# A change to a kernel

A Trainium2 kernel in raw Bass for eight cores. Each change is traced through the code before it is run; then its result is given, and at the end why.

## The inputs

From the reference program:

~~~python
D_MODEL = 2048
BATCH = 1
SEQ = 256
DEPTH = 1
GRID_W = 64
NA_HEADS = 16
NA_HEAD_DIM = 64
NA_WIDTH = NA_HEADS * NA_HEAD_DIM
NA_WIN_R = 8
NA_WIN_C = 16
GLA_HEADS = 4
GLA_DK = D_MODEL // (2 * GLA_HEADS)
GLA_DV = D_MODEL // GLA_HEADS
GLA_K = GLA_HEADS * GLA_DK
GLA_V = GLA_HEADS * GLA_DV
GLA_GATE_RANK = 16
GLA_TAU = 16.0
GLA_CHUNK = 64
PEER_HEADS = 8
PEER_NKEYS = 128
PEER_N = PEER_NKEYS * PEER_NKEYS
PEER_DKEY = 256
PEER_TOPK = 16
PEER_BLOCK = 128
PLE_DIM = 256
LN_EPS = 1e-5
DEEPNORM_ALPHA = (2.0 * DEPTH) ** 0.25
DEEPNORM_BETA = (8.0 * DEPTH) ** -0.25
IN_SPLITS = (NA_WIDTH, NA_WIDTH, NA_WIDTH, GLA_K, GLA_K, GLA_V, GLA_V, GLA_GATE_RANK, GLA_GATE_RANK, D_MODEL, D_MODEL)
IN_WIDTH = sum(IN_SPLITS)
IN_SPLIT_POINTS = tuple(int(c) for c in np.cumsum(IN_SPLITS)[:-1])
kernel_name = 'hybrid_natten_gla_peer_encoder'
_drawn_inputs = setup_inputs
def setup_inputs(seed: int = 0) -> dict:
    key = jax.random.key(seed)
    ks = jax.random.split(key, 25)
    def nrm(k, shape, scale):
        return jax.random.normal(k, shape, jnp.float32) * scale
    L, D = DEPTH, D_MODEL
    return {
        'x': nrm(ks[0], (BATCH, SEQ, D), 1.0),
        'p': nrm(ks[1], (L, BATCH, SEQ, PLE_DIM), 1.0),
        'ln_emb_g': 1.0 + nrm(ks[2], (D,), 0.02),
        'ln_emb_b': nrm(ks[3], (D,), 0.02),
        'w_in': nrm(ks[4], (L, D, IN_WIDTH), D ** -0.5),
        'b_in': nrm(ks[5], (L, IN_WIDTH), 0.01),
        'na_rpb': nrm(ks[6], (L, NA_HEADS, 2 * NA_WIN_R - 1, 2 * NA_WIN_C - 1), 0.1),
        'gla_gk_up_f': nrm(ks[7], (L, GLA_GATE_RANK, GLA_K), GLA_GATE_RANK ** -0.5),
        'gla_gk_bias_f': nrm(ks[8], (L, GLA_K), 0.01),
        'gla_gk_up_b': nrm(ks[9], (L, GLA_GATE_RANK, GLA_K), GLA_GATE_RANK ** -0.5),
        'gla_gk_bias_b': nrm(ks[10], (L, GLA_K), 0.01),
        'gla_norm_g': 1.0 + nrm(ks[11], (L, GLA_DV), 0.02),
        'w_proj_a': nrm(ks[12], (L, NA_WIDTH, D), NA_WIDTH ** -0.5),
        'w_proj_b': nrm(ks[13], (L, GLA_V, D), GLA_V ** -0.5),
        'w_out': nrm(ks[14], (L, D, D), DEEPNORM_BETA * D ** -0.5),
        'ln_a_g': 1.0 + nrm(ks[15], (L, D), 0.02),
        'ln_a_b': nrm(ks[16], (L, D), 0.02),
        'peer_wq': nrm(ks[17], (L, D, PEER_HEADS * PEER_DKEY), D ** -0.5),
        'peer_sub_keys': nrm(ks[18], (L, PEER_HEADS, 2, PEER_NKEYS, PEER_DKEY // 2), (PEER_DKEY // 2) ** -0.5),
        'peer_u': nrm(ks[19], (L, PEER_N, D), D ** -0.5),
        'peer_v': nrm(ks[20], (L, PEER_N, D), DEEPNORM_BETA),
        'w_ple': nrm(ks[21], (L, PLE_DIM, D), DEEPNORM_BETA * PLE_DIM ** -0.5),
        'w_ple_gate': nrm(ks[22], (L, D, D), D ** -0.5),
        'ln_b_g': 1.0 + nrm(ks[23], (L, D), 0.02),
        'ln_b_b': nrm(ks[24], (L, D), 0.02),
    }
def setup_inputs(seed=0):
    import zlib
    import numpy as np
    out = dict(_drawn_inputs(seed))
    spreads = {}
    factors = {'b_in': 2.969,
     'na_rpb': 2.956,
     'gla_gk_bias_f': 8.0,
     'gla_gk_bias_b': 8.0,
     'gla_norm_g': 3.68,
     'ln_b_g': 2.88,
     'ln_b_b': 2.837}
    for name, (base, spread) in spreads.items():
        noise = np.random.default_rng([zlib.crc32(name.encode()), seed]).standard_normal(out[name].shape)
        drawn = base * np.exp(spread * noise) if base else spread * noise
        out[name] = jnp.asarray(drawn.astype(out[name].dtype))
    for name, factor in factors.items():
        out[name] = (out[name] * factor).astype(out[name].dtype)
    return out
~~~

## The kernel

This version passes the check below. Parts that the changes do not touch are left out, as marked.

~~~python
from contextlib import ExitStack
import concourse.bass as bass
from concourse import mybir
CORES = 8
P = 128
D = 2048
T = 256
OWN = T // CORES
KC = D // P
FOLD = P // OWN
FW = D // FOLD
BLOCKS = T // P
NA_HEADS, NA_DIM, GRID_W, WIN_R, WIN_C = 16, 64, 64, 8, 16
NA_W = NA_HEADS * NA_DIM
GLA_HEADS, DK, DV, RANK, TAU = 4, 256, 512, 16, 16.0
GLA_K = GLA_HEADS * DK
KB = GLA_K // P
PEER_HEADS, NKEYS, TOPK = 8, 128, 16
HP = 2 * PEER_HEADS
SLOTS = PEER_HEADS * TOPK * OWN // P
PLE = 256
EPS = 1e-5
ALPHA = 2.0 ** 0.25
LOWEST = -3.0e38
MASKED = -1.0e30
DECAY_W = T + OWN
NEAR = T // GRID_W * (OWN + WIN_C // 2)
FAR = NEAR - P
C_NQ, C_NK, C_NV = 0, NA_W, 2 * NA_W
C_GQ, C_GK = 3 * NA_W, 3 * NA_W + GLA_K
C_GV = C_GK + GLA_K
C_GG = C_GV + D
C_LR = C_GG + D
C_GA = C_LR + 2 * RANK
C_GB = C_GA + D
RING = 9
TILE = D
HEAVY = {"gk": T, "nk": NEAR, "nv": NEAR}
SHARE = {"gk": 9, "nk": 5, "nv": 5}
SPREAD = ("gq", "nq", "gg", "ga", "gb", "gv", "pb")
LATE = ("pa", "wo", "wq", "pg", "ple")
TILES_OF = {"gq": 8, "nq": 8, "gk": 8, "nk": 8, "nv": 8, "gg": KC, "ga": KC, "gb": KC, "gv": KC, "pa": NA_W // P,
            "pb": KC, "wo": KC, "wq": KC, "pg": KC, "ple": PLE // P}
LEAD, TRAIL = 10, 10
IN_COLS = {"gq": C_GQ, "nq": C_NQ, "gk": C_GK, "nk": C_NK, "nv": C_NV, "gg": C_GG, "ga": C_GA, "gb": C_GB, "gv": C_GV}
IN_AT = {m: sum(TILES_OF[n] for n in list(IN_COLS)[:i]) for i, m in enumerate(IN_COLS)}
def _stream():
    lights = [(m, k) for m in SPREAD for k in range(TILES_OF[m])]
    heavies = [(m, k) for m in HEAVY for k in range(TILES_OF[m])]
    order, done, share = [], 0, 0
    for m, k in heavies:
        upto = LEAD + share * (len(lights) - TRAIL - LEAD) // sum(SHARE[n] for n, _ in heavies)
        order += lights[done:upto] + [(m, k)]
        done, share = upto, share + SHARE[m]
    order += lights[done:] + [(m, k) for m in LATE for k in range(TILES_OF[m])]
    for at, tile in ((2, ("rank", 0)), (4, ("up", 0)), (8, ("up", 1))):
        order.insert(at, tile)
    return order
STREAM = _stream()
AT = {tile: n for n, tile in enumerate(STREAM)}
DONE = {m: AT[m, n - 1] + 1 for m, n in TILES_OF.items()}
GATHERS = len(STREAM)
LIGHT = SPREAD + LATE + ("y",)
LIGHT_AT = {m: n for n, m in enumerate(LIGHT)}
LIGHT_BANK = {m: 4 + n % 2 for n, m in enumerate(LIGHT)}
SHORT = ([f"decay{n}" for n in range(2 * KB)] +
         ["gq_t", "nq_t", "att", "emb_stat", "emb_gain", "emb_shift", "row_sums"] +
         [f"att_h{n}" for n in range(KC // 4)] +
         ["norm", "na_s0", "na_s1", "na_p0", "na_p1", "o_t", "na_out", "m_t", "a_sum", "a_var", "h2_t"] +
         [f"rows{n}" for n in range(FOLD)] +
         ["pq_t", "key_scores", "b_sum", "b_var"])
SHORT_AT = {name: n for n, name in enumerate(SHORT)}
FOLDED = ["emb_g", "emb_b", "a_g", "a_b", "b_g", "b_b", "norm", "gg", "ga", "gb", "gv", "q"]
K_IDENT = 0
K_GROUP = K_IDENT + P
K_SAME = K_GROUP + P
K_TOKEN = K_SAME + P
K_MASK = K_TOKEN + OWN
K_IOTA = K_MASK + 2 * BLOCKS * OWN
K_SUMS = K_IOTA + TOPK
K_COLS = K_SUMS + BLOCKS * 2 * DECAY_W
V_GAIN, V_SHIFT = 0, KC
V_GK = 2 * KC
V_NK = V_GK + KB
V_NV = V_NK + KB
V_RANK = V_NV + KB
V_COLS = V_RANK + 1
class Line:
    def __init__(self, eng, sem, nop=False):
        self.eng, self.sem, self.n, self.nop = eng, sem, 0, nop
    def step(self, ins):
        self.n += 1
        ins.then_inc(self.sem, 1)
        self.eng.wait_ge(self.sem, self.n)
        if self.nop:
            self.eng.nop(nofuse=True)
def encoder_layer(nc, x_in, x_fold, consts, vectors, folded, na_bias, w_in, w_rank, decay_up,
                  w_proj_a, w_proj_b, w_out, p_t, w_ple, peer_wq, keys, w_ple_gate, peer_u, peer_v, out):
    F32, U32 = mybir.dt.float32, mybir.dt.uint32
    ALU, ACT, AX = mybir.AluOpType, mybir.ActivationFunctionType, mybir.AxisListType
    with ExitStack() as ctx:
        def sb(name, cols, dt=F32):
            return ctx.enter_context(nc.sbuf_tensor(name, [P, cols], dt))
        def sem(name):
            return ctx.enter_context(nc.semaphore(name))
        ring = sb("weight_ring", RING * TILE)
        const = sb("constants", K_COLS)
        vec = sb("vector_table", V_COLS)
        fold = sb("folded_tables", 3 * FW)
        xn = sb("x_normed", BLOCKS * D)
        h_t = sb("h_features", KC * T)
        logs = sb("decay_logs", 2 * BLOCKS * GLA_K)
        decay = sb("decays", 2 * KB * DECAY_W)
        k_t = sb("keys_by_feature", KB * T)
        bias = sb("na_bias_table", 4 * NEAR)
        gq = sb("gla_q", DK)
        nq = sb("na_q", 256)
# ... lines 118 to 122 left out
        y_t = sb("na_out_t", KB * OWN)
# ... lines 124 to 145 left out
        small = sb("small", 32)
        hidden = sb("hidden", 3 * SLOTS)
        gate = sb("expert_gate", SLOTS)
        experts = sb("expert_index", SLOTS, U32)
        top_i = sb("top_index", 4 * TOPK, U32)
        pair_p = sb("pair_pos", 2 * TOPK, U32)
        ranks = sb("pair_ranks", 4 * TOPK, U32)
        logs_abs = decay[:, 0:2 * BLOCKS * GLA_K]
        att_h = decay[:, 0:KC * P]
        na_v = logs[:, 0:2 * NA_W]
        na_s = logs[:, 2 * NA_W:2 * NA_W + 4 * NEAR]
        na_pt = logs[:, 3 * NA_W:3 * NA_W + 8 * P]
        na_vt = k_t[:, 0:KB * NEAR]
        key_t = xn[:, 0:HP * NKEYS]
        rows = xn[:, D:2 * D]
        scores = h_t[:, 0:4 * NKEYS]
        score_rest = h_t[:, 512:1024]
        pairs = h_t[:, 1024:1536]
        pair_rest = h_t[:, 1536:2048]
        match = h_t[:, 2048:2560]
        top_v = h_t[:, 2560:2624]
        top_f = h_t[:, 2624:2688]
        pair_v = h_t[:, 2688:2720]
        ranks_f = h_t[:, 2720:2784]
        row_col = h_t[:, 2784:2848]
        gate_sum = h_t[:, 2848:2852]
        ps = ctx.enter_context(nc.psum_tensor("psum", [P, 8 * FW], F32))
        def bank(n, a=0, b=FW, p0=0, p1=P):
            return ps[p0:p1, n * FW + a:n * FW + b]
        ident = const[:, K_IDENT:K_IDENT + P]
        same = const[:, K_SAME:K_SAME + P]
# ... lines 177 to 179 left out
        def mask(d):
            a = K_MASK + d * BLOCKS * OWN
            m = const[:, a:a + BLOCKS * OWN].rearrange("p (j i) -> p j i", j=BLOCKS)
            return m.unsqueeze(2).to_broadcast([P, BLOCKS, GLA_HEADS, OWN])
        def decay_sums(tb, d):
            a = K_SUMS + (tb * 2 + d) * DECAY_W
            return const[:, a:a + DECAY_W]
        def folded_table(name, a=0, b=FW):
            n = FOLDED.index(name)
            return 32 * (n % 4), n // 4 * FW + a, n // 4 * FW + b
        def column(at):
            return vec[:, at:at + 1]
        def slot(pos, a=0, b=TILE, p0=0, p1=P):
            s = pos % RING * TILE
            return ring[p0:p1, s + a:s + b]
# ... lines 195 to 199 left out
        tile_used, hidden_done, rows_used = sem("tile_used"), sem("hidden_done"), sem("rows_used")
        consts_set = sem("consts_set")
        dve_line, act_line, top_line = sem("dve_line"), sem("act_line"), sem("top_line")
        emb_var, emb_std, emb_shift, own_stat_ready = (sem(n) for n in ("emb_var", "emb_std", "emb_shift", "own_stat_ready"))
        normed = [sem("normed_0"), sem("normed_1")]
        turned, feat_act, feat_dve = sem("x_turned"), sem("features_act"), sem("features_dve")
        rank_taken, z_min, z_abs = (sem(n) for n in ("rank_taken", "z_min", "z_abs"))
        log_done, logs_ready, decayed = sem("log_done"), sem("logs_ready"), sem("decayed")
        short_done = sem("short_done")
        short_taken = [sem("short_taken_6"), sem("short_taken_7")]
        light_taken = [sem("light_taken_4"), sem("light_taken_5")]
        heavy_act, heavy_dve = sem("all_tokens_taken_act"), sem("all_tokens_taken_dve")
        att_ready, sums_ready, shift_ready = sem("att_ready"), sem("row_sums_ready"), sem("att_shift_ready")
        gg_sig, a_sig, b_sig, rms_done = (sem(n) for n in ("gla_gate_sig", "sig_a_ready", "sig_b_ready", "rms_done"))
        na_max, na_exp, na_probs, na_v_turned, na_v_act, na_v_dve = (sem(n) for n in (
            "na_max", "na_exp", "na_probs", "na_v_turned", "na_v_act", "na_v_dve"))
        gains_done = sem("gains_done")
        merged, ln_square, h2_ready, out_ready = (sem(n) for n in (
            "merged", "ln_square", "h2_ready", "out_ready"))
        ple_sig, rest_ready, gates_shifted, gates_exp = (sem(n) for n in (
            "ple_sig", "residual2_ready", "gates_shifted", "gates_exp"))
        experts_ready, gelu_done, weights_ready = sem("experts_ready"), sem("gelu_done"), sem("expert_weights_ready")
        out_stored = sem("out_stored")
        def short_bank(name):
            return 6 + SHORT_AT[name] % 2
        def wait_short(eng, name):
            eng.wait_ge(short_done, SHORT_AT[name] + 1)
        def wait_short_taken(eng, name):
            n = SHORT_AT[name]
            eng.wait_ge(short_taken[n % 2], n // 2 + 1)
        def wait_light_taken(eng, m):
            n = LIGHT_AT[m]
            eng.wait_ge(light_taken[n % 2], n // 2 + 1)
        emitted = []
        def short_free(pe, name):
            n = SHORT_AT[name]
            emitted.append(name)
            assert len(emitted) == n + 1
            if n >= 2:
                pe.wait_ge(short_taken[n % 2], n // 2)
        block = ctx.enter_context(nc.Block())
        @block.sync
        def _(sp):
            def source(m, k):
                whole = {"pa": w_proj_a, "pb": w_proj_b, "wo": w_out, "wq": peer_wq, "pg": w_ple_gate, "ple": w_ple}
                if m in whole:
                    return slot(AT[m, k]), whole[m][k * P:(k + 1) * P, :]
                if m in IN_AT:
                    return slot(AT[m, k]), w_in[IN_AT[m] + k]
                if m == "rank":
                    return slot(AT[m, k], 0, KC * 64), w_rank
                return slot(AT[m, k], 0, GLA_K, 32 * k, 32 * (k + 1)), decay_up[k]
            sp.dma_start(const[:, 0:K_SAME], consts[:, 0:K_SAME]).then_inc(ident_landed, 16)
            sp.dma_start(vec[:], vectors).then_inc(ident_landed, 16)
            for tt in range(BLOCKS):
                for half in range(2):
# ... lines 256 to 258 left out
            for r in range(4):
                sp.dma_start(fold[32 * r:32 * r + FOLD, :], folded[r]).then_inc(fold_landed, 16)
            for pos, (m, k) in enumerate(STREAM):
                if (m, k) == ("up", 0):
                    sp.dma_start(const[:, K_SAME:K_COLS], consts[:, K_SAME:K_COLS]).then_inc(tables_landed, 16)
                if pos >= RING:
                    sp.wait_ge(tile_used, pos - RING + 1)
                dst, src = source(m, k)
                sp.dma_start(dst, src).then_inc(landed[pos % RING], 16)
            sp.wait_ge(out_ready, 1)
            sp.dma_start(out, tmp[:]).then_inc(out_stored, 16)
            sp.wait_ge(out_stored, 16)
        @block.gpsimd
        def _(pool):
            pool.wait_ge(tile_used, AT["gk", 0])
            pool.dma_start(h_own[:], x_fold).then_inc(own_landed, 16)
            pool.dma_start(bias[:], na_bias).then_inc(own_landed, 16)
# ... lines 276 to 279 left out
            for n in range(2 * SLOTS):
                if n < RING:
                    pool.wait_ge(tile_used, GATHERS + n - RING + 1)
                elif n < SLOTS + RING:
                    pool.wait_ge(hidden_done, n - RING + 1)
# ... lines 285 to 292 left out
        def _(pe):
            def mm(dst, lhs, rhs, start, stop):
                return pe.matmul(dst, lhs, rhs, start=start, stop=stop, skip_group_check=True)
            def spread(dst, name, a=0, b=FW, stop=True):
                p, a, b = folded_table(name, a, b)
                return mm(dst, group[p:p + FOLD, :], fold[p:p + FOLD, a:b], True, stop)
            def arrive(pos):
                pe.wait_ge(landed[pos % RING], 16 * (pos // RING + 1))
            pe.wait_ge(ident_landed, 32)
            for tt in range(BLOCKS):
# ... lines 303 to 312 left out
            def low_rank():
                arrive(AT["rank", 0])
                for k in range(KC):
                    ins = mm(bank(0, 0, T, 0, 64), slot(AT["rank", 0], k * 64, (k + 1) * 64), h_t[:, k * T:(k + 1) * T],
                             k == 0, k == KC - 1)
                ins.then_inc(tile_used, 1)
            def expand(d):
                if d == 0:
                    pe.wait_ge(rank_taken, 1)
                else:
                    pe.wait_ge(z_abs, 1)
                arrive(AT["up", d])
                r = slice(32 * d, 32 * d + RANK + 1)
                for tb in range(BLOCKS):
                    for n in range(2):
                        ins = mm(bank(2 * tb + n), rank_t[r, tb * P:(tb + 1) * P],
                                 slot(AT["up", d], n * FW, (n + 1) * FW, r.start, r.stop), True, True)
                ins.then_inc(tile_used, 1)
            def own_columns(c):
                return lambda k: h_t[:, k * T:k * T + OWN]
            def blocks_of(t):
                return lambda c: lambda k: t[:, k % 4 * P + k // 4 * OWN:k % 4 * P + (k // 4 + 1) * OWN]
            def light(m, k, lhs, table):
# ... lines 336 to 349 left out
                for j in range(per):
                    for c in range(FOLD):
                        a = j * (D // 2) + c * width
                        ins = mm(bank(b, 0, width, OWN * c, OWN * (c + 1)), lhs(c)(per * k + j), slot(pos, a, a + width),
                                 table is None and k == 0, last and j == per - 1)
                ins.then_inc(tile_used, 1)
            def heavy(m, k):
                pos, tokens = AT[m, k], HEAVY[m]
                if k == 0:
                    n = list(HEAVY).index(m)
                    if n > 0:
                        pe.wait_ge(heavy_act, n)
                        pe.wait_ge(heavy_dve, n)
                    else:
                        pe.wait_ge(z_abs, 2)
                arrive(pos)
                for j in range(2):
                    kk, last = 2 * k + j, k == 7 and j == 1
                    for fb in range(KB):
                        a, o = j * (D // 2) + fb * P, fb % 2 * T
                        ins = mm(bank(fb // 2, o, o + tokens), slot(pos, a, a + P), h_t[:, kk * T:kk * T + tokens],
                                 kk == 0 and fb % 2 == 0, last)
                ins.then_inc(tile_used, 1)
            def turn(name, src, blocks, dst=None):
                b = short_bank(name)
                short_free(pe, name)
                for n in range(blocks):
                    ins = pe.transpose(bank(b, n * P, (n + 1) * P), src[:, n * P:(n + 1) * P], ident)
                ins.then_inc(short_done, 1)
            def decay_exponents(n):
                d, fb = n // KB, n % KB
                name = f"decay{n}"
                pe.wait_ge(logs_ready, 2)
                pe.wait_ge(tables_landed, 16)
                short_free(pe, name)
                for tb in range(BLOCKS):
                    a = (d * BLOCKS + tb) * GLA_K + fb * P
                    ins = mm(bank(short_bank(name), 0, DECAY_W), logs[:, a:a + P], decay_sums(tb, d), tb == 0, tb == BLOCKS - 1)
                ins.then_inc(short_done, 1)
# ... lines 389 to 401 left out
            def att_row_sums():
                pe.wait_ge(att_ready, 1)
                short_free(pe, "row_sums")
                for jb in range(BLOCKS):
                    ins = mm(bank(short_bank("row_sums"), 0, P), ones[:], att[:, jb * P:(jb + 1) * P], jb == 0, jb == BLOCKS - 1)
                ins.then_inc(short_done, 1)
            def att_of_h(n):
                name = f"att_h{n}"
                short_free(pe, name)
                for q in range(4):
                    for jb in range(BLOCKS):
                        a = jb * D + (4 * n + q) * P
                        ins = mm(bank(short_bank(name), q * P, (q + 1) * P), xn[:, a:a + P], att[:, jb * P:(jb + 1) * P],
                                 jb == 0, jb == BLOCKS - 1)
                ins.then_inc(short_done, 1)
            def own_statistics():
                pe.wait_ge(own_stat_ready, 1)
                short_free(pe, "emb_stat")
                mm(bank(short_bank("emb_stat"), 0, 2), same[0:OWN, :], own_stat[0:OWN, :], True, True).then_inc(short_done, 1)
            def short_table(job, name):
                short_free(pe, job)
                spread(bank(short_bank(job)), name).then_inc(short_done, 1)
            def na_scores(e):
                name = f"na_s{e}"
                pe.wait_ge(heavy_act, 2)
                pe.wait_ge(heavy_dve, 2)
                wait_short_taken(pe, "nq_t")
                short_free(pe, name)
                r = slice(64 * e, 64 * e + 64)
                for b in range(2):
                    for c in range(FOLD):
                        ins = mm(bank(short_bank(name), b * NEAR, (b + 1) * NEAR, OWN * c, OWN * (c + 1)),
                                 nq_t[r, b * P + c * OWN:b * P + (c + 1) * OWN],
                                 k_t[r, (2 * c + b) * T:(2 * c + b) * T + NEAR], True, True)
                ins.then_inc(short_done, 1)
            def na_turn(jb):
                name, keys_n = f"na_p{jb}", P if jb == 0 else FAR
                pe.wait_ge(na_probs, 1)
                short_free(pe, name)
                for g in range(4):
                    a = g * NEAR + jb * P
                    ins = pe.transpose(bank(short_bank(name), g * P, (g + 1) * P, 0, keys_n), na_s[:, a:a + keys_n], ident)
                ins.then_inc(short_done, 1)
            def na_turn_values():
                pe.wait_ge(heavy_act, 3)
                pe.wait_ge(heavy_dve, 3)
                for fb in range(KB):
                    pe.transpose(bank(fb // 4, fb % 4 * P, (fb % 4 + 1) * P), na_vt[:, fb * NEAR:fb * NEAR + P], ident)
                for fb in range(KB):
                    ins = pe.transpose(bank(2 + fb // 4, fb % 4 * P, (fb % 4 + 1) * P, 0, FAR),
                                       na_vt[:, fb * NEAR + P:(fb + 1) * NEAR], ident)
                ins.then_inc(na_v_turned, 1)
            def na_values():
                wait_short_taken(pe, "na_p0")
                wait_short_taken(pe, "na_p1")
                pe.wait_ge(na_v_act, 1)
                pe.wait_ge(na_v_dve, 1)
                short_free(pe, "na_out")
                n = short_bank("na_out")
                for c in range(FOLD):
                    for b in range(2):
                        for e in range(2):
                            o, h, p = (2 * c + b) * OWN, 4 * c + 2 * b + e, (2 * e + b) * P + c * OWN
                            dst = bank(n, o, o + OWN, 64 * e, 64 * e + 64)
                            v = slice(h * NA_DIM, (h + 1) * NA_DIM)
                            mm(dst, na_v[:, v], na_pt[:, p:p + OWN], True, False)
                            ins = mm(dst, na_v[0:FAR, NA_W + v.start:NA_W + v.stop],
                                     na_pt[0:FAR, 4 * P + p:4 * P + p + OWN], False, True)
                ins.then_inc(short_done, 1)
            def final_gains():
                for n, name in enumerate(("a_g", "a_b", "b_g", "b_b")):
                    ins = spread(bank(n), name)
                ins.then_inc(gains_done, 1)
            def add_groups(name, col):
                short_free(pe, name)
                mm(bank(short_bank(name), 0, 1), same, small[:, col:col + 1], True, True).then_inc(short_done, 1)
            def norm_sums(x, m, n):
                wait_light_taken(pe, m)
                add_groups(f"{x}_sum", 0)
                pe.wait_ge(ln_square, n)
                add_groups(f"{x}_var", 2)
            def repeat_rows(c):
                name = f"rows{c}"
                short_free(pe, name)
                r = slice(OWN * c, OWN * (c + 1))
                mm(bank(short_bank(name)), same[r, :], h2[r, :], True, True).then_inc(short_done, 1)
            def key_scores():
                wait_short_taken(pe, "pq_t")
                pe.wait_ge(keys_landed, 16)
                short_free(pe, "key_scores")
                n = short_bank("key_scores")
                for q in range(4):
                    for c in range(FOLD):
                        ins = mm(bank(n, q * NKEYS, (q + 1) * NKEYS, OWN * c, OWN * (c + 1)),
                                 t_b[:, q * P + c * OWN:q * P + (c + 1) * OWN],
                                 key_t[:, (4 * c + q) * NKEYS:(4 * c + q + 1) * NKEYS], True, True)
                ins.then_inc(short_done, 1)
            def gq_turned():
                wait_light_taken(pe, "gq")
                turn("gq_t", gq, 2)
            def nq_turned():
                wait_light_taken(pe, "nq")
                turn("nq_t", nq, 2)
            def o_turned():
                wait_light_taken(pe, "gv")
                turn("o_t", tmp, 4)
            def pq_turned():
                wait_light_taken(pe, "wq")
                turn("pq_t", tmp, 4)
# ... lines 511 to 519 left out
            after[first + 2].append(lambda: short_table("emb_gain", "emb_g"))
            after[first + 3].append(lambda: short_table("emb_shift", "emb_b"))
            after[first + 5].append(att_row_sums)
            for n in range(KC // 4):
                after[first + 6 + n].append(lambda n=n: att_of_h(n))
            after[first + 10].append(lambda: short_table("norm", "norm"))
            first = AT["nk", 7] + 3
            for n in range(2):
                after[first + n].append(lambda n=n: na_scores(n))
                after[first + 6 + n].append(lambda n=n: na_turn(n))
            first = AT["nv", 7] + 2
            after[first].append(na_turn_values)
            after[first + 3].append(na_values)
            after[first + 4].append(final_gains)
            for c in range(FOLD):
                after[AT["wq", 2 + 2 * c]].append(lambda c=c: repeat_rows(c))
            after[AT["pg", 0]].append(pq_turned)
            after[AT["pg", 1]].append(key_scores)
            weight_of = {"gq": (own_columns, ("q", 0, 256)), "nq": (own_columns, ("q", 256, 512)),
                         "gg": (own_columns, ("gg",)), "ga": (own_columns, ("ga",)), "gb": (own_columns, ("gb",)),
                         "gv": (lambda c: lambda k: att_h[:, k * P + c * OWN:k * P + (c + 1) * OWN], ("gv",)),
                         "pa": (lambda c: lambda k: y_t[:, k * OWN:(k + 1) * OWN], None),
                         "pb": (blocks_of(t_a), None), "wo": (blocks_of(t_b), None),
                         "wq": (blocks_of(t_a), None), "pg": (blocks_of(t_a), None),
                         "ple": (lambda c: lambda k: p_own[:, k * OWN:(k + 1) * OWN], None)}
            for pos, (m, k) in enumerate(STREAM):
                if k == 0 and m not in HEAVY:
                    if m == "gv":
                        wait_short_taken(pe, "att_h2")
                        wait_short_taken(pe, "att_h3")
                    if m == "pa":
                        wait_short_taken(pe, "na_out")
                    if m == "pb":
                        o_turned()
                        wait_short_taken(pe, "o_t")
                    if m == "ple":
                        pe.wait_ge(own_landed, 16 * 3)
                    if m == "wo":
                        pe.wait_ge(merged, 1)
                        turn("m_t", cur, 4)
                        wait_short_taken(pe, "m_t")
                    if m == "wq":
                        norm_sums("a", "wo", 1)
                        pe.wait_ge(h2_ready, 1)
                        turn("h2_t", h2, 4)
                        wait_short_taken(pe, "h2_t")
                if m == "rank":
                    low_rank()
# ... lines 568 to 577 left out
            for g in range(SLOTS):
                if g % (SLOTS // 2) == 0:
                    pe.wait_ge(weights_ready, g // (SLOTS // 2) + 1)
                pos = GATHERS + SLOTS + g
                pe.wait_ge(gathered[pos % RING], 16 * ((SLOTS + g) // RING + 1))
                for c in range(FOLD):
                    ins = mm(bank(LIGHT_BANK["y"], 0, FW, OWN * c, OWN * (c + 1)), w_sel[:, g * OWN:(g + 1) * OWN],
# ... lines 585 to 588 left out
        def _(act):
            line = Line(act, act_line)
            def taken(name, ins):
                ins.then_inc(short_taken[SHORT_AT[name] % 2], 1)
            def copy_short(name, dst, a=0, b=FW):
                wait_short(act, name)
                taken(name, act.activation(dst, bank(short_bank(name), a, b), ACT.Copy))
# ... lines 596 to 605 left out
            for g in range(4):
# ... lines 607 to 610 left out
                ins.then_inc(feat_act, 1)
            act.wait_ge(tile_used, AT["rank", 0] + 1)
            act.activation(rank_t[0:64, :], bank(0, 0, T, 0, 64), ACT.Identity,
                           bias=vec[0:64, V_RANK:V_RANK + 1]).then_inc(rank_taken, 1)
            half = BLOCKS * GLA_K
            for d in range(2):
                act.wait_ge(z_min, d + 1)
                act.activation(logs_abs[:, d * half:(d + 1) * half], ps[:, 0:half], ACT.Abs).then_inc(z_abs, 1)
            act.wait_ge(z_abs, 2)
            for d in range(2):
# ... lines 621 to 623 left out
            for d in range(2):
                v = logs_abs[:, d * half:(d + 1) * half]
                act.activation(v, v, ACT.Ln, bias=1.0).then_inc(log_done, 1)
            def take_light(m, dst, func, scale=1.0, width=FW):
                act.wait_ge(tile_used, DONE[m])
                return act.activation(dst, bank(LIGHT_BANK[m], 0, width), func, scale=scale)
            def light_out(m, ins):
                ins.then_inc(light_taken[LIGHT_AT[m] % 2], 1)
            act.wait_ge(logs_ready, 2)
            for n in range(2 * KB):
# ... lines 634 to 639 left out
                if n == 10:
                    light_out("nq", take_light("nq", nq[:], ACT.Copy, scale=NA_DIM ** -0.5, width=256))
            def take_heavy(m, at, dst, step, tokens):
                act.wait_ge(tile_used, DONE[m])
                for fb in range(KB // 2):
                    o = fb % 2 * T
                    ins = act.activation(dst[:, fb * step:fb * step + tokens], bank(fb // 2, o, o + tokens),
                                         ACT.Identity, bias=column(at + fb))
                ins.then_inc(heavy_act, 1)
            copy_short("nq_t", nq_t[:], 0, 256)
            take_light("gg", tmp[:], ACT.Sigmoid).then_inc(gg_sig, 1)
# ... lines 651 to 658 left out
            take_heavy("nk", V_NK, k_t, T, NEAR)
            act.wait_ge(na_max, 1)
            for g in range(4):
                v = na_s[:, g * NEAR:(g + 1) * NEAR]
                ins = act.activation(v, v, ACT.Exp, bias=small[:, 8 + g:9 + g], accum_out=small[:, 12 + g:13 + g])
            ins.then_inc(na_exp, 1)
            copy_short("na_p0", na_pt[:, 0:4 * P])
            wait_light_taken(act, "gg")
            act.wait_ge(tile_used, DONE["gv"])
            line.step(act.activation(tmp[:], bank(LIGHT_BANK["gv"]), ACT.Square, accum_out=small[:, 4:5]))
            act.activation(small[:, 5:6], small[:, 4:5], ACT.Sqrt, bias=eps[:], scale=1.0 / DV).then_inc(rms_done, 1)
            copy_short("o_t", t_a[:])
            wait_short(act, "na_s1")
            take_heavy("nv", V_NV, na_vt, NEAR, NEAR)
            act.wait_ge(na_v_turned, 1)
            act.activation(na_v[:, 0:NA_W], ps[:, 0:NA_W], ACT.Copy).then_inc(na_v_act, 1)
            copy_short("na_out", y_t[:], 0, KB * OWN)
            copy_short("m_t", t_b[:])
            def norm_spread(x):
                name = f"{x}_var"
                wait_short_taken(act, f"{x}_sum")
                act.activation(tmp[:], cur[:], ACT.Square, bias=small[:, 1:2], accum_out=small[:, 2:3]).then_inc(ln_square, 1)
                wait_short(act, name)
                ins = act.activation(small[:, 3:4], bank(short_bank(name), 0, 1), ACT.Sqrt, bias=eps[:], scale=1.0 / D)
                taken(name, ins)
            norm_spread("a")
            copy_short("h2_t", t_a[:])
            for c in range(FOLD):
                copy_short(f"rows{c}", rows[:, c * FW:(c + 1) * FW])
# ... lines 688 to 701 left out
        def _(dve):
            line = Line(dve, dve_line)
            def taken(name, ins):
                ins.then_inc(short_taken[SHORT_AT[name] % 2], 1)
            dve.memset(ones[:], 1.0)
# ... lines 707 to 736 left out
            for d in range(2):
                dve.wait_ge(tile_used, AT["up", d] + 1)
                dve.tensor_scalar(logs[:, d * half:(d + 1) * half], ps[:, 0:half], 0.0, None, ALU.min).then_inc(z_min, 1)
            dve.wait_ge(z_min, 2)
            for d in range(2):
# ... lines 742 to 747 left out
            wait_short_taken(dve, "gq_t")
            wait_short_taken(dve, f"decay{2 * KB - 2}")
            wait_short_taken(dve, f"decay{2 * KB - 1}")
            def light_out(m, ins):
                ins.then_inc(light_taken[LIGHT_AT[m] % 2], 1)
            def take_heavy(m, at, dst, step, tokens):
                dve.wait_ge(tile_used, DONE[m])
                for fb in range(KB // 2, KB):
                    o = fb % 2 * T
                    ins = dve.tensor_scalar(dst[:, fb * step:fb * step + tokens], bank(fb // 2, o, o + tokens),
                                            column(at + fb), None, ALU.add)
                ins.then_inc(heavy_dve, 1)
            q_heads = gq_t[:].rearrange("p (b h t) -> p h b t", b=2, h=GLA_HEADS)
            by_block = decay[:].rearrange("p (d f c) -> p d f c", d=2, c=DECAY_W)
# ... lines 762 to 768 left out
            take_heavy("gk", V_GK, k_t, T, T)
            dve.wait_ge(heavy_dve, 1)
            dve.wait_ge(heavy_act, 1)
            for d in range(2):
                v = by_block[:, d, :, 0:T]
# ... lines 774 to 777 left out
            def heads(x):
                return x[:].rearrange("p (j h i) -> p j h i", j=BLOCKS, h=GLA_HEADS)
# ... lines 780 to 784 left out
            wait_short_taken(dve, "att")
            dve.tensor_tensor(att[:], att[:], att_b[:], ALU.add).then_inc(att_ready, 1)
            wait_short(dve, "emb_stat")
            taken("emb_stat", dve.tensor_copy(fold_stat[:], bank(short_bank("emb_stat"), 0, 2)))
# ... lines 789 to 812 left out
            wait_light_taken(dve, "gg")
            wait_short(dve, "norm")
            taken("norm", dve.tensor_tensor(silu[:], silu[:], bank(short_bank("norm")), ALU.mult))
            dve.wait_ge(decayed, 1)
            take_heavy("nk", V_NK, k_t, T, NEAR)
            for e in range(2):
                name, s = f"na_s{e}", slice(2 * e * NEAR, 2 * (e + 1) * NEAR)
                wait_short(dve, name)
                taken(name, dve.tensor_tensor(na_s[:, s], bank(short_bank(name), 0, 2 * NEAR), bias[:, s], ALU.add))
            wait_short_taken(dve, "na_s0")
            wait_short_taken(dve, "na_s1")
            by_head = na_s.rearrange("p (g j) -> p g j", g=4)
            line.step(dve.tensor_reduce(small[:, 16:20], by_head, AX.X, ALU.max))
            dve.tensor_scalar(small[:, 8:12], small[:, 16:20], -1.0, None, ALU.mult).then_inc(na_max, 1)
            dve.wait_ge(na_exp, 1)
            line.step(dve.reciprocal(small[:, 20:24], small[:, 12:16]))
            dve.tensor_tensor(by_head, by_head, small[:, 20:24].unsqueeze(2).to_broadcast([P, 4, NEAR]),
                              ALU.mult).then_inc(na_probs, 1)
            wait_short(dve, "na_p1")
            taken("na_p1", dve.tensor_copy(na_pt[0:FAR, 4 * P:8 * P], bank(short_bank("na_p1"), 0, 4 * P, 0, FAR)))
            dve.wait_ge(rms_done, 1)
            wait_short_taken(dve, "norm")
            line.step(dve.reciprocal(small[:, 6:7], small[:, 5:6]))
            ins = dve.scalar_tensor_tensor(out=tmp[:], in0=bank(LIGHT_BANK["gv"]), scalar=small[:, 6:7], in1=silu[:],
                                           op0=ALU.mult, op1=ALU.mult)
            light_out("gv", ins)
            wait_short(dve, "na_s1")
            take_heavy("nv", V_NV, na_vt, NEAR, NEAR)
            dve.wait_ge(na_v_turned, 1)
            dve.tensor_copy(na_v[0:FAR, NA_W:2 * NA_W], ps[0:FAR, NA_W:2 * NA_W]).then_inc(na_v_dve, 1)
            wait_light_taken(dve, "gb")
            dve.wait_ge(tile_used, DONE["pb"])
            light_out("pb", dve.tensor_tensor(cur[:], sig_b[:], bank(LIGHT_BANK["pb"]), ALU.mult))
            wait_light_taken(dve, "ga")
            dve.wait_ge(tile_used, DONE["pa"])
            light_out("pa", dve.tensor_tensor(sig_a[:], sig_a[:], bank(LIGHT_BANK["pa"]), ALU.mult))
            wait_light_taken(dve, "pb")
            wait_light_taken(dve, "pa")
            dve.tensor_tensor(cur[:], cur[:], sig_a[:], ALU.add).then_inc(merged, 1)
            def layer_norm(x, n, gain, shift, dst, done):
                wait_short(dve, f"{x}_sum")
                ins = dve.tensor_scalar(small[:, 1:2], bank(short_bank(f"{x}_sum"), 0, 1), -1.0 / D, None, ALU.mult)
# ... lines 855 to 862 left out
                dve.scalar_tensor_tensor(out=dst[:], in0=cur[:], scalar=small[:, 7:8], in1=bank(shift),
                                         op0=ALU.mult, op1=ALU.add).then_inc(done, 1)
            dve.wait_ge(tile_used, DONE["wo"])
            wait_short_taken(dve, "emb_shift")
            ins = dve.scalar_tensor_tensor(out=cur[:], in0=h_own[:], scalar=ALPHA, in1=bank(LIGHT_BANK["wo"]),
# ... lines 868 to 871 left out
            def best16(x, left, values, index):
                top.step(dve.max(values[:, 0:8], x))
                top.step(dve.max_index(index[:, 0:8], values[:, 0:8], x))
                top.step(dve.match_replace(left, values[:, 0:8], x, LOWEST))
                top.step(dve.max(values[:, 8:16], left))
                top.step(dve.max_index(index[:, 8:16], values[:, 8:16], left))
# ... lines 878 to 910 left out
            dve.scalar_tensor_tensor(out=experts[:], in0=row_col[:, 0:2 * TOPK], scalar=float(NKEYS),
                                     in1=row_col[:, 2 * TOPK:4 * TOPK], op0=ALU.mult, op1=ALU.add).then_inc(experts_ready, 1)
            dve.wait_ge(gates_exp, 1)
            by_head16 = gate[:].rearrange("p (h k) -> p h k", h=2)
# ... lines 915 to 917 left out
            wait_light_taken(dve, "pg")
            dve.wait_ge(tile_used, DONE["ple"])
            line.step(dve.tensor_tensor(rest[:], sig_a[:], bank(LIGHT_BANK["ple"]), ALU.mult))
            line.step(dve.scalar_tensor_tensor(out=rest[:], in0=h2[:], scalar=ALPHA, in1=rest[:], op0=ALU.mult, op1=ALU.add))
            wait_short_taken(dve, f"rows{FOLD - 2}")
            wait_short_taken(dve, f"rows{FOLD - 1}")
            def expert_weights(half):
                n = SLOTS // 2
                a, b = half * n, (half + 1) * n
                dve.wait_ge(gelu_done, half + 1)
                w = hidden[:, 2 * SLOTS + a:2 * SLOTS + b]
                line.step(dve.tensor_tensor(w, hidden[:, SLOTS + a:SLOTS + b], gate[:, a:b], ALU.mult))
                dve.tensor_tensor(w_sel[:, a * OWN:b * OWN].rearrange("p (g t) -> p g t", t=OWN),
                                  token.unsqueeze(1).to_broadcast([P, n, OWN]),
                                  w.unsqueeze(2).to_broadcast([P, n, OWN]), ALU.mult).then_inc(weights_ready, 1)
            for g in range(SLOTS):
                pos = GATHERS + g
                dve.wait_ge(gathered[pos % RING], 16 * (g // RING + 1))
                dve.scalar_tensor_tensor(out=slot(pos), in0=slot(pos), scalar=1.0, in1=rows, op0=ALU.mult, op1=ALU.mult,
                                         accum_out=hidden[:, g:g + 1]).then_inc(hidden_done, 1)
# ... lines 938 to 945 left out
def _own_tokens(core):
    import numpy as np
    own = np.arange(core * OWN, (core + 1) * OWN)
    start = np.clip(own % GRID_W - WIN_C // 2, 0, GRID_W - WIN_C)
    col = np.arange(T) % GRID_W
    near = (col >= start.min()) & (col < start.min() + NEAR * GRID_W // T)
    assert near[own].all() and start.max() + WIN_C <= start.min() + NEAR * GRID_W // T
    far = ~near
    near[own] = False
    return own, np.concatenate([own, np.flatnonzero(near), np.flatnonzero(far)])
# ... lines 956 to 958 left out
    first, last = own[0], own[-1]
# ... lines 960 to 970 left out
    sums = np.zeros((2, T, DECAY_W), np.float32)
# ... lines 972 to 978 left out
def _shared(a):
# ... lines 980 to 985 left out
        at = C_LR + d * RANK
# ... lines 987 to 997 left out
    tables = {"emb_g": a["ln_emb_g"], "emb_b": a["ln_emb_b"], "a_g": a["ln_a_g"], "a_b": a["ln_a_b"],
              "b_g": a["ln_b_g"], "b_b": a["ln_b_b"], "norm": np.tile(a["gla_norm_g"].reshape(-1), FOLD),
# ... lines 1000 to 1003 left out
    tiles = []
    for m, at in IN_COLS.items():
# ... lines 1006 to 1032 left out
def kernel(**inputs):
# ... lines 1034 to 1040 left out
    args = {n: nc.dram_tensor(n, v.shape, mybir.dt.from_np(v.dtype), kind="ExternalInput").ap()
            for n, v in maps[0].items()}
    out = nc.dram_tensor("out", (P, FW), mybir.dt.float32, kind="ExternalOutput").ap()
# ... lines 1044 to 1048 left out
~~~

## The check

Each version is built for the chip and then run in the instruction-level simulator with its race detector on. The run must end, and the outputs must be finite and agree with the reference within bounds. A version can fail by a data race, a semaphore race, a deadlock, NaN or inf, wrong values, a read of memory that it has not written, or a refusal by the build. The simulator fills memory that was never written with NaN and refuses most reads of bytes that still belong to an earlier tile.

## Change 1, to the kernel above

~~~diff
--- before.py
+++ after.py
@@ -26,6 +26,7 @@
 DECAY_W = T + OWN
 NEAR = T // GRID_W * (OWN + WIN_C // 2)
 FAR = NEAR - P
+FAR_V = NA_W // FOLD
 C_NQ, C_NK, C_NV = 0, NA_W, 2 * NA_W
 C_GQ, C_GK = 3 * NA_W, 3 * NA_W + GLA_K
 C_GV = C_GK + GLA_K
@@ -152,10 +153,9 @@
         ranks = sb("pair_ranks", 4 * TOPK, U32)
         logs_abs = decay[:, 0:2 * BLOCKS * GLA_K]
         att_h = decay[:, 0:KC * P]
-        na_v = logs[:, 0:2 * NA_W]
+        na_v = logs[:, 0:NA_W + FAR_V]
         na_s = logs[:, 2 * NA_W:2 * NA_W + 4 * NEAR]
-        na_pt = logs[:, 3 * NA_W:3 * NA_W + 8 * P]
-        na_vt = k_t[:, 0:KB * NEAR]
+        na_pt = logs[:, 3 * NA_W:3 * NA_W + 5 * P]
         key_t = xn[:, 0:HP * NKEYS]
         rows = xn[:, D:2 * D]
         scores = h_t[:, 0:4 * NKEYS]
@@ -211,8 +211,7 @@
         heavy_act, heavy_dve = sem("all_tokens_taken_act"), sem("all_tokens_taken_dve")
         att_ready, sums_ready, shift_ready = sem("att_ready"), sem("row_sums_ready"), sem("att_shift_ready")
         gg_sig, a_sig, b_sig, rms_done = (sem(n) for n in ("gla_gate_sig", "sig_a_ready", "sig_b_ready", "rms_done"))
-        na_max, na_exp, na_probs, na_v_turned, na_v_act, na_v_dve = (sem(n) for n in (
-            "na_max", "na_exp", "na_probs", "na_v_turned", "na_v_act", "na_v_dve"))
+        na_max, na_exp, na_probs = sem("na_max"), sem("na_exp"), sem("na_probs")
         gains_done = sem("gains_done")
         merged, ln_square, h2_ready, out_ready = (sem(n) for n in (
             "merged", "ln_square", "h2_ready", "out_ready"))
@@ -365,6 +364,15 @@
                 arrive(pos)
                 for j in range(2):
                     kk, last = 2 * k + j, k == 7 and j == 1
+                    if m == "nv":
+                        for n in range(2):
+                            a = j * (D // 2) + n * FW
+                            mm(bank(n), h_t[:, kk * T:kk * T + P], slot(pos, a, a + FW), kk == 0, last)
+                        for q in range(FOLD):
+                            a = j * (D // 2) + q * FAR_V
+                            ins = mm(bank(2, 0, FAR_V, FAR * q, FAR * (q + 1)), h_t[:, kk * T + P:kk * T + NEAR],
+                                     slot(pos, a, a + FAR_V), kk == 0, last)
+                        continue
                     for fb in range(KB):
                         a, o = j * (D // 2) + fb * P, fb % 2 * T
                         ins = mm(bank(fb // 2, o, o + tokens), slot(pos, a, a + P), h_t[:, kk * T:kk * T + tokens],
@@ -435,27 +443,25 @@
                                  k_t[r, (2 * c + b) * T:(2 * c + b) * T + NEAR], True, True)
                 ins.then_inc(short_done, 1)
             def na_turn(jb):
-                name, keys_n = f"na_p{jb}", P if jb == 0 else FAR
+                name = f"na_p{jb}"
                 pe.wait_ge(na_probs, 1)
                 short_free(pe, name)
+                n = short_bank(name)
                 for g in range(4):
-                    a = g * NEAR + jb * P
-                    ins = pe.transpose(bank(short_bank(name), g * P, (g + 1) * P, 0, keys_n), na_s[:, a:a + keys_n], ident)
+                    a = g * NEAR
+                    if jb == 0:
+                        ins = pe.transpose(bank(n, g * P, (g + 1) * P), na_s[:, a:a + P], ident)
+                        continue
+                    for c in range(FOLD):
+                        r = slice(OWN * c, OWN * (c + 1))
+                        ins = mm(bank(n, g * OWN, (g + 1) * OWN, r.start, r.stop), na_s[r, a + P:a + NEAR], ident[r, r],
+                                 True, True)
                 ins.then_inc(short_done, 1)
-            def na_turn_values():
-                pe.wait_ge(heavy_act, 3)
-                pe.wait_ge(heavy_dve, 3)
-                for fb in range(KB):
-                    pe.transpose(bank(fb // 4, fb % 4 * P, (fb % 4 + 1) * P), na_vt[:, fb * NEAR:fb * NEAR + P], ident)
-                for fb in range(KB):
-                    ins = pe.transpose(bank(2 + fb // 4, fb % 4 * P, (fb % 4 + 1) * P, 0, FAR),
-                                       na_vt[:, fb * NEAR + P:(fb + 1) * NEAR], ident)
-                ins.then_inc(na_v_turned, 1)
             def na_values():
                 wait_short_taken(pe, "na_p0")
                 wait_short_taken(pe, "na_p1")
-                pe.wait_ge(na_v_act, 1)
-                pe.wait_ge(na_v_dve, 1)
+                pe.wait_ge(heavy_act, 3)
+                pe.wait_ge(heavy_dve, 3)
                 short_free(pe, "na_out")
                 n = short_bank("na_out")
                 for c in range(FOLD):
@@ -465,8 +471,9 @@
                             dst = bank(n, o, o + OWN, 64 * e, 64 * e + 64)
                             v = slice(h * NA_DIM, (h + 1) * NA_DIM)
                             mm(dst, na_v[:, v], na_pt[:, p:p + OWN], True, False)
-                            ins = mm(dst, na_v[0:FAR, NA_W + v.start:NA_W + v.stop],
-                                     na_pt[0:FAR, 4 * P + p:4 * P + p + OWN], False, True)
+                            r, z = slice(FAR * c, FAR * (c + 1)), NA_W + (2 * b + e) * NA_DIM
+                            f = 4 * P + (2 * e + b) * OWN
+                            ins = mm(dst, na_v[r, z:z + NA_DIM], na_pt[r, f:f + OWN], False, True)
                 ins.then_inc(short_done, 1)
             def final_gains():
                 for n, name in enumerate(("a_g", "a_b", "b_g", "b_b")):
@@ -528,8 +535,7 @@
                 after[first + n].append(lambda n=n: na_scores(n))
                 after[first + 6 + n].append(lambda n=n: na_turn(n))
             first = AT["nv", 7] + 2
-            after[first].append(na_turn_values)
-            after[first + 3].append(na_values)
+            after[first + 2].append(na_values)
             after[first + 4].append(final_gains)
             for c in range(FOLD):
                 after[AT["wq", 2 + 2 * c]].append(lambda c=c: repeat_rows(c))
@@ -668,11 +674,8 @@
             line.step(act.activation(tmp[:], bank(LIGHT_BANK["gv"]), ACT.Square, accum_out=small[:, 4:5]))
             act.activation(small[:, 5:6], small[:, 4:5], ACT.Sqrt, bias=eps[:], scale=1.0 / DV).then_inc(rms_done, 1)
             copy_short("o_t", t_a[:])
-            wait_short(act, "na_s1")
-            take_heavy("nv", V_NV, na_vt, NEAR, NEAR)
-            act.wait_ge(na_v_turned, 1)
-            act.activation(na_v[:, 0:NA_W], ps[:, 0:NA_W], ACT.Copy).then_inc(na_v_act, 1)
-            copy_short("na_out", y_t[:], 0, KB * OWN)
+            act.wait_ge(tile_used, DONE["nv"])
+            act.activation(na_v[:, 0:FW], bank(0), ACT.Copy).then_inc(heavy_act, 1)
             copy_short("m_t", t_b[:])
             def norm_spread(x):
                 name = f"{x}_var"
@@ -829,17 +832,19 @@
             dve.tensor_tensor(by_head, by_head, small[:, 20:24].unsqueeze(2).to_broadcast([P, 4, NEAR]),
                               ALU.mult).then_inc(na_probs, 1)
             wait_short(dve, "na_p1")
-            taken("na_p1", dve.tensor_copy(na_pt[0:FAR, 4 * P:8 * P], bank(short_bank("na_p1"), 0, 4 * P, 0, FAR)))
+            taken("na_p1", dve.tensor_copy(na_pt[:, 4 * P:5 * P], bank(short_bank("na_p1"), 0, P)))
             dve.wait_ge(rms_done, 1)
             wait_short_taken(dve, "norm")
             line.step(dve.reciprocal(small[:, 6:7], small[:, 5:6]))
             ins = dve.scalar_tensor_tensor(out=tmp[:], in0=bank(LIGHT_BANK["gv"]), scalar=small[:, 6:7], in1=silu[:],
                                            op0=ALU.mult, op1=ALU.mult)
             light_out("gv", ins)
-            wait_short(dve, "na_s1")
-            take_heavy("nv", V_NV, na_vt, NEAR, NEAR)
-            dve.wait_ge(na_v_turned, 1)
-            dve.tensor_copy(na_v[0:FAR, NA_W:2 * NA_W], ps[0:FAR, NA_W:2 * NA_W]).then_inc(na_v_dve, 1)
+            dve.wait_ge(tile_used, DONE["nv"])
+            dve.tensor_copy(na_v[:, FW:NA_W + FAR_V], ps[:, FW:NA_W + FAR_V]).then_inc(heavy_dve, 1)
+            wait_short(dve, "na_out")
+            by_chunk = [x.rearrange("p (k t) -> p k t", k=KB) for x in (y_t[:], bank(short_bank("na_out"), 0, KB * OWN))]
+            shift = vec[:, V_NV:V_NV + KB].unsqueeze(2).to_broadcast([P, KB, OWN])
+            taken("na_out", dve.tensor_tensor(by_chunk[0], by_chunk[1], shift, ALU.add))
             wait_light_taken(dve, "gb")
             dve.wait_ge(tile_used, DONE["pb"])
             light_out("pb", dve.tensor_tensor(cur[:], sig_b[:], bank(LIGHT_BANK["pb"]), ALU.mult))
~~~

### Trace

**Step 1. The diff, hunk by hunk.**
- Constants: `FAR_V = NA_W // FOLD` = 1024 // 4 = 256. `NEAR` = 4 × 40 = 160 and `FAR` = 32.
- Aliases in `logs` (4096 columns): `na_v` is 0:1280, `na_pt` is 3072:3712, and `na_s` stays 2048:2688. `na_vt` is gone.
- Semaphores: `na_v_turned`, `na_v_act` and `na_v_dve` are gone.
- `heavy`: a branch for "nv" writes banks 0, 1 and 2 with tokens on partitions.
- `na_turn(1)`: 32×32 identity products go into columns 0:128 of its short bank.
- `na_turn_values` is removed, and `na_values` waits on `heavy_act` and `heavy_dve` at 3.
- `na_values`: far operands come from partitions 32c.
- Schedule: `na_values` is emitted at `first + 2`.
- ACT: one copy of bank 0 increments `heavy_act`. The `na_out` copy is removed.
- DVE: one copy of banks 1 and 2, a narrower `na_p1` copy, and `na_out` taken with a bias add.

**Step 2. The value projection.** `mm(bank(n), h_t[:, kk * T:kk * T + P], slot(pos, a, a + FW), kk == 0, last)` contracts 128 features. For k=0, j=0, kk is 0 and start is set: bank 0 gets values 0:512 from slot columns 0:512, and bank 1 gets 512:1024. At k=3, j=1, kk=7, a is 1024 and 1536 with no start. At k=7, j=1, kk=15, stop is set. The old loop read feature block fb at `j * (D // 2) + fb * P`, so the tile's columns are already in natural feature order.

For bank 2, q=0..3 writes partitions 32q:32q+32 and columns 0:256, tokens 128:160, values 256q onward. Could the four starts clear one another? The Trainium skill's "PSUM" page makes the zero region the bank times the written quadrants. Each q owns one quadrant, so no sum loses its bits. `continue` skips only the old inner loop, and `ins` holds the q=3 product for the `tile_used` increment.

**Step 3. Are banks 0 to 2 free, and are they read in time?** At k=0, n is 2, so PE waits for both heavy semaphores at 2, after the nk reads. ACT and DVE wait `tile_used >= DONE["nv"]`. The "TensorE: Matmul & The Clock Gate" page of the Trainium skill says matmuls complete in program order, so the last increment covers all 16 contraction chunks. ACT reads bank 0. DVE reads `ps[:, FW:NA_W + FAR_V]`, columns 512:1280: bank 1 and half of bank 2. The two engines use disjoint banks. All 128 partitions of bank 2 columns 0:256 were written by q=0..3.

`final_gains` overwrites banks 0 to 3 at `first + 4`. `na_values` at `first + 2` has already waited for both semaphores at 3 on the same PE queue, which closes it. Bank 3 was last read by nk, covered by the wait at 2.

**Step 4. Overwriting `logs`.** ACT writes 0:512 and DVE writes 512:1280. Could a decay product still be reading `logs`? Those products precede nv tile 7 on PE, so `tile_used` at `DONE["nv"]` covers them. PE waited `logs_ready` at 2 before them, which also orders the DVE writes that produced the logs. `na_s` begins at 2048 and `na_pt` at 3072, so neither overlaps. The removed `wait_short(..., "na_s1")` protected `k_t` from being overwritten by `na_vt`; nothing writes `k_t` at that place now.

**Step 5. Probability transposes.** `na_s` has token i of group c on partition 32c+i, and block g = 2e+b from column 160g. For g=0, c=0 the product takes `na_s[0:32, 128:160]` and `ident[0:32, 0:32]`: output partition is the far key, output column is the token. For g=2, c=1 it writes partitions 32:64, columns 64:96. For g=3, c=3 it takes `na_s[96:128, 608:640]` and writes partitions 96:128, columns 96:128. Both operands start on partition 32c, and K, M and N are all 32.

Do concurrent row tiles collide in the bank? Row tile c writes only quadrant c, and the PSUM page describes the collision for different row tiles as one bank × quadrant. Each quadrant here sees one row tile. Repeated starts harm nothing because no product accumulates. DVE copies `bank(short_bank("na_p1"), 0, P)`, all of which was written, into `na_pt[:, 512:640]`.

**Step 6. The value product.** Head h = 4c+2b+e has value column 64h = 256c + 64(2b+e). The far copy puts that on partition block c at `NA_W + (2 * b + e) * NA_DIM`, exactly z. The far probabilities are at `4 * P + (2 * e + b) * OWN`, matching g. First trip: rows 0:32, z=1024, f=512. Middle trip c=1, b=1, e=0: h=6, rows 32:64, z=1152, f=544. Last trip: h=15, rows 96:128, z=1216, f=608; its end, 640, fits `na_pt`.

The near product has start True and clears bits only for its own quadrants. The far product follows immediately, so its columns were just written and it adds. Later starts clear bits of finished columns only. Is a K=32 operand at partition 96 legal? The skill's tile positions are 0/32/64/96, and 64 output partitions start at 0 or 64. Both operands begin at the same partition.

**Step 7. The bias moved past attention.** DVE divides the exponentials by their accumulated row sum, so each row over 160 keys sums to one. Adding a value bias after the product is then the same mathematically. Output column block is 2c+b and partition is 64e+d: feature (2c+b)·128+64e+d, which is `V_NV + 2c + b` of `vec`. `shift` broadcasts the eight columns over 32 tokens. Views are [128, 8, 32] for `y_t`, the PSUM bank and `shift`; one tensor input is in PSUM, and the output is in SBUF.

**Step 8. Short bank order and counts.** `SHORT_AT` gives na_p0 30, na_p1 31, o_t 32, na_out 33, m_t 34, a_sum 35. Is o_t emitted first? Lights number 96 and pb 0 is light 80. For nv 7, `upto` = 10 + 147·76//152 = 83, so pb 0 precedes it and `o_turned` has run. `na_values` is four positions after nv 7, within the 13 remaining lights and before pa.

PE frees bank 7 for na_out with `short_taken[1] >= 16`, reached by na_p1. DVE increments it to 17 after `wait_short(dve, "na_out")` at 34. The pa wait is 33//2+1 = 17, and a_sum also needs 17. One engine issues the increments for 31 and 33, so their order is fixed. The pa wait also publishes `y_t` to PE.

**Step 9. Can the new DVE wait form a cycle?** DVE increments `heavy_dve` to 3 before waiting for na_out. ACT reaches `heavy_act` 3 after o_t, whose gv input DVE released earlier. PE needs neither the pb nor the pa release before `na_values`; tiles between are pb, accumulating in bank 4. After na_out DVE waits for pb completion, and PE goes on. ACT's later m_t wait depends on `merged`, produced by DVE afterwards. No cycle appears.

**Step 10. Remaining operands.** DVE already reads `vec` columns in gk, so that table is present. The left-out parts of `light`, `_shared` and `layer_norm` are not needed for the new indexing beyond the natural order shown by the old loop. SBUF allocation does not grow, as only aliases changed.

**Step 11. Forecast.** No fault follows from the traced lines. The riskiest access is the far value product with partitions 32c. It is closed by the matching layouts `z = NA_W + (2 * b + e) * NA_DIM` and `f = 4 * P + (2 * e + b) * OWN`, with the waits on `heavy_act` and `heavy_dve` at 3 and on `na_p1`. A pass is expected; the remaining doubt is a builder rule on the small row tiles.

Verdict before the run: it passes the check (chance of passing: 88 in 100).

### Result

The version failed with a data race.

~~~text
PsumBankConflict: PSUM bank conflict (core 0): PE WRITE(psum) and the earlier PE WRITE(psum) both use PSUM bank 7, partitions 0-31, and nothing orders them: the earlier instruction is PE instruction #978 and engine PE is only synchronized with PE instructions through #956. PSUM collision: two Tensor Engine matmuls from different row tiles (stationary operands at SBUF partitions 0 and 32, tiling mode 32x64) write the same PSUM bank quadrant (partitions 0-63 and 0-63) without ordering. The PE array runs different row tiles of one tiling mode concurrently; on trn2 this is NRT error 1004 (PSUM_COLLISION) at 4 or more fp32 columns per matmul and silently wrong sums at 1-2 columns.
Prior Instruction I-1881 :  PE Matmult out=[dt.float32@psum_set+3616:[[4096, 64], [1, 32]]] in=[dt.float32@decay_logs_set+3616:[[4096, 32], [1, 32]], dt.float32@decay_logs_set+1152:[[4096, 32], [1, 64]]] start_tensor_calc=False stop_tensor_calc=True tile_size=(32, 64) tile_position=(0, 0) 
Current Instruction I-1885 :  PE Matmult out=[dt.float32@psum_set+3648:[[4096, 64], [1, 32]]] in=[dt.float32@decay_logs_set+134656:[[4096, 32], [1, 32]], dt.float32@decay_logs_set+132096:[[4096, 32], [1, 64]]] start_tensor_calc=False stop_tensor_calc=True tile_size=(32, 64) tile_position=(32, 0) 
~~~

## Trying a fix

The message names two PE writes to bank 7, partitions 0-63, from stationary partitions 0 and 32. Column 3616 is 7 × 512 + 32: the far product at c=0, b=1, e=0. Column 3648 is o=64: c=1, b=0, e=0. Change 1 set the far rows to `r = slice(FAR * c, FAR * (c + 1))`, so each c is another row tile, while `dst` spans quadrants chosen by e alone. Every c therefore writes the same quadrants, and `na_values` has no wait between groups. Disjoint columns and issue order do not help. The repair chosen here makes PE wait for one group's completion before the next. In `na_turn(1)` row tile c writes only quadrant c, so it needs nothing. A self-wait keeps the packed layout and the single `na_out` bank.

~~~diff
--- before.py
+++ after.py
@@ -213,5 +213,5 @@
         gg_sig, a_sig, b_sig, rms_done = (sem(n) for n in ("gla_gate_sig", "sig_a_ready", "sig_b_ready", "rms_done"))
         na_max, na_exp, na_probs = sem("na_max"), sem("na_exp"), sem("na_probs")
-        gains_done = sem("gains_done")
+        gains_done, na_group_done = sem("gains_done"), sem("na_group_done")
         merged, ln_square, h2_ready, out_ready = (sem(n) for n in (
             "merged", "ln_square", "h2_ready", "out_ready"))
@@ -466,4 +466,7 @@
                 n = short_bank("na_out")
                 for c in range(FOLD):
+                    if c > 0:
+                        ins.then_inc(na_group_done, 1)
+                        pe.wait_ge(na_group_done, c)
                     for b in range(2):
                         for e in range(2):
~~~

The last far product of groups 0, 1 and 2 raises `na_group_done` to 1, 2 and 3, and PE waits for each count before the next row tile starts. The fourth group keeps its single `short_done` increment. Each wait follows its own producer, so no cycle arises, and one semaphore replaces three removed ones. Remaining risks are a rule about near and far tiling modes, which the message does not raise, and value errors hidden behind this stop. Chance of passing: 88 in 100.

The patched version passed the check.

The pass confirms that the waits on `na_group_done` remove the reported conflict, and that the values and the other waits hold in the simulator; it was not run on a chip. The patch cures the fault. A self-wait was not the only possible repair: a separate bank for each row tile would also keep the writes apart. The patch gives up the overlap across three group boundaries, and holds the next group's full-row near products too, though only its far products change row tile. The packed layout stays, and no other printed place needs mending.

## Why change 1 failed

The Trainium skill's "PSUM" page gives the rule: different row tiles of one tiling mode must not write one bank × quadrant concurrently. Before the change, `na_v[0:FAR, ...]` kept every far product on row tile 0.

A chip may be harmed: the page measured error 1004 at 4 or more columns, and these have 32. Two full-row near products are issued between the pair, and the second writes the same two quadrants; the run does not show whether a chip would still meet the collision with them in between.

The trace in hindsight. Step 6 went wrong. It proved the indices of `ins = mm(dst, na_v[r, z:z + NA_DIM], na_pt[r, f:f + OWN], False, True)` and the legality of partition 96, but never asked which row tiles share an output quadrant. It assumed that legal tile positions plus correct accumulation bits were enough.

Step 5 had asked exactly that question of `na_turn`, where rows and output both move with c, and had cited the bank × quadrant rule. Setting c=0 and c=1 beside e=0 in the value loop would have shown the meeting.

Step 11 called the far product the riskiest access, but closed it with layouts and with waits that all come before the loop, none of which orders one PE matmul inside it against another. The patched version adds that order. The short-bank indices of step 8 and its position of pb 0 hold on recounting.

To carry over. When a change moves a small-K matmul's operands to different 32-partition groups, list for each row tile the PSUM bank and quadrants it writes; two row tiles of one tiling mode that write one bank × quadrant with no wait on completion between them can collide even at disjoint columns, and program order on the Tensor Engine does not satisfy the check.
